# A recurrent-state mixing layer with gated convolution branch and output projections

A Trainium2 kernel in Tile, and a series of changes to it. Each change is traced through the code, then its result is given.

Sixteen-step `gemm` calls on PE project the scaled input `xn` into PSUM, and each `tick()` between steps advances generators that hold the rest of the work. For each of eight channel groups, `wkv` builds scaled operands `ar` and `bk`, inverts small triangular blocks on DVE and carries a state through eight chunks of 64 tokens in `suv` and `sf`. `conv` applies a 31-tap filter to the gated product `u` and sums the results into `csum`, while `samples` handles the eight single-token columns. PE issues in code order throughout and DVE does so while `order` is open; the waits for data come from tracked reads, writes and tile releases. Intermediate results pass through DRAM tiles such as `oa_d`, `c_d` and `gb_d` before the final projections.

## The inputs

The reference program's inputs, by name, type and shape:

~~~text
x_prompt: float32 [1, 512, 2048]
x_sample: float32 [8, 1, 2048]
state_shift: float32 [1, 8, 3200]
state_wkv: float32 [1, 8, 16, 64, 64]
state_conv: float32 [1, 8, 30, 1024]
p_prompt: float32 [1, 1, 512, 256]
p_sample: float32 [1, 8, 1, 256]
norm_g: float32 [1, 2048]
w_in: float32 [1, 2048, 11392]
shift_mu: float32 [1, 3200]
w0: float32 [1, 1024]
w_lora_b: float32 [1, 64, 1024]
a0: float32 [1, 1024]
a_lora_b: float32 [1, 64, 1024]
k_k: float32 [1, 1024]
k_a: float32 [1, 1024]
r_k: float32 [1, 16, 64]
lnx_g: float32 [1, 1024]
lnx_b: float32 [1, 1024]
w_proj_a: float32 [1, 1024, 2048]
conv_w: float32 [1, 31, 1024]
conv_b: float32 [1, 1024]
cln_g: float32 [1, 1024]
cln_b: float32 [1, 1024]
w_proj_b: float32 [1, 1024, 2048]
w_out: float32 [1, 2048, 2048]
w_ple: float32 [1, 256, 2048]
w_ple_gate: float32 [1, 2048, 2048]
final_g: float32 [2048]
~~~

## The kernel

This version passes the check below. Parts that the changes do not touch are left out, as marked.

~~~python
import math
from contextlib import ExitStack
import numpy as np
import concourse.bass as bass
import concourse.tile as tile
from concourse import mybir
F32 = mybir.dt.float32
F32R = mybir.dt.float32r
AF = mybir.ActivationFunctionType
ALU = mybir.AluOpType
AX = mybir.AxisListType
PSUM = bass.MemoryType.PSUM
DRAM = bass.MemoryType.DRAM
P = 128
T = 520
NPR = 512
NS = 8
HF = T // 2
KD = 16
NCH = 8
CDEC = math.exp(-0.5)
RMS_EPS = 1e-6
LN_EPS = 1e-5
GN_EPS = 64e-5
WB, AHEAD, LAST, WARM = 4, 3, 12, 14
O_MU, O_W0, O_A0, O_KK, O_KA, O_RK, O_LG, O_LB = 0, 25, 33, 41, 49, 57, 65, 73
O_CW, O_CB, O_CG, O_CBB, O_FG, N_PRM = 81, 329, 337, 345, 353, 369
C_ID, C_GM, C_RM, C_TT, N_CST = 0, 128, 320, 576, 832
GROUPS = ([range(2 * _g, 2 * _g + 2) for _g in range(8)],
          [range(0, 1), range(12, 13), range(1, 4), range(4, 8), range(13, 16), range(8, 12)])
ON_POOL = ((1, 5, 9, 13), (12, 13, 14, 15))
M_R, M_K, M_V, M_L, M_GA, M_GLA, M_GLB, M_GB, M_SA, M_SB = 0, 8, 16, 24, 25, 33, 41, 49, 57, 73
TILES = [M_L]
# ... lines 34 to 37 left out
ROOM = -1
LAG = 1.0
class Paced:
    def __init__(self, engine, charge):
        self.engine, self.charge = engine, charge
    def __getattr__(self, name):
        f = getattr(self.engine, name)
        def call(*args, **kw):
            self.charge(name, max(math.prod(x.shape[1:]) for x in (*args, *kw.values()) if hasattr(x, "shape")))
            return f(*args, **kw)
        return call
def body(nc, tc, a):
    with ExitStack() as es:
        es.enter_context(tc.manual_schedule(engines={mybir.EngineType.PE}))
        pool = lambda name, **k: es.enter_context(tc.tile_pool(name=name, **k))
# ... lines 53 to 58 left out
        def dtile(name, shape):
            return dr.tile(shape, F32, name=name, tag=name)
# ... lines 61 to 70 left out
        def work(us):
            clock["dve"] = max(clock["dve"], clock["pe"]) + us
        def pe_work(name, n):
            clock["pe"] += 0.13 if n > 32 else 0.04
# ... lines 75 to 77 left out
        def tt(eng, out, x, y, op):
            eng.tensor_tensor(out, x, y, op=op)
        def split(x, hi, lo):
            behind.append(act(hi, x, AF.Copy))
            tt(vec, lo, x, hi.bitcast(F32), ALU.subtract)
# ... lines 83 to 97 left out
        def load():
            n = len(loaded)
            if n >= late:
                loaded.append([])
                for k in (0, 4):
                    w = xp.tile([P, T], F32, name="wx", tag="x")[:, :NPR].rearrange("p (k m) -> p k m", m=P)
# ... lines 104 to 106 left out
            w = wp.tile([P, 8, P], F32, name="w", bufs=2)
# ... lines 108 to 110 left out
        def prepare():
            n = len(ready)
            ready.append([])
            for w in loaded[n]:
                wh = wp.tile([P, 4, P], F32R, name="wh", bufs=WB)
                wl = wp.tile([P, 4, P], F32R, name="wl", bufs=WB)
                for k in ((slice(0, 1), slice(1, 4)) if n == 0 and not ready[n] else (slice(0, 4),)):
                    behind.append(act(wh[:, k], w[:, k], AF.Copy))
                    lows.append((wl[:, k], w[:, k], wh[:, k].bitcast(F32)))
                ready[n].append((wh, wl))
                yield 2
        def prepares():
            while len(ready) < len(seq):
                while len(loaded) < min(len(ready) + (5 if len(ready) > late - 3 else 2 if len(ready) > 1 else 1), len(seq)):
                    load()
                yield from prepare()
        lows = []
        def lower():
            while lows:
                tt(vec, *lows.pop(0), ALU.subtract)
        stream = prepares()
        used, now = [0], [None, None]
        gens = []
        def start(g, first=False):
            gens.append([0, g, False, {True: 0, False: 1}.get(first, first)])
            gens.sort(key=lambda e: e[3])
        def tick():
            for e in list(gens):
                if e[0] > 0:
                    e[0] -= 1
                    continue
                if e[2] and clock["dve"] > clock["pe"] + LAG:
                    continue
                try:
                    n = next(e[1])
                except StopIteration:
                    gens.remove(e)
                    continue
                e[0], e[2] = (0, True) if n == ROOM else ((n or 1) - 1, False)
# ... lines 150 to 167 left out
        def gemm(nk, xs, hs=(0, 1)):
            o = pm.tile([P, 2, 512], F32, name="mm")
            for k in range(nk):
                step(k, nk, xs[k], [o[:, h, :HF] for h in range(2)], hs)
                tick()
            return o[:, :, :HF] if len(hs) == 2 else o[:, hs[0], :HF]
        def drain():
            while gens:
                clock["pe"] += 0.72
                tick()
        def half(h):
            return slice(64 * h, 64 * h + 64)
        def quarter(i):
            return slice(32 * i, 32 * i + 32)
        v2 = lambda ap: ap.rearrange("p (h t) -> p h t", h=2)
        eps = cp.tile([P, 4], F32, name="eps")
# ... lines 184 to 186 left out
        prm = cp.tile([P, N_PRM], F32, name="prm")
        col = lambda o, i: prm[:, o + i:o + i + 1]
        nsh = cp.tile([P, 25, 9], F32, name="nsh")
        bvs = cp.tile([P, 8, NS], F32, name="bvs")
        sls = cp.tile([P, 8, NS], F32, name="sls")
        tw2 = cp.tile([P, 2, T], F32R, name="tw2")
        rs = cp.tile([P, T], F32, name="rs")
        zero = cp.tile([P, HF], mybir.dt.bfloat16, name="zero")
        vec.memset(zero, 0.0)
        o = pa.tile([P, 512], F32, name="aux", tag="aux")
# ... lines 197 to 199 left out
        sx = sxs.enter_context(tc.tile_pool(name="sx", bufs=1))
        xn, xts = [], []
        def take(k):
            x = sx.tile([P, T + 1], F32, name="x", bufs=16)
            dma(out=x, in_=a["xT"][k])
            xh = xp.tile([P, T], F32R, name="xh", tag="x")
            xl = xp.tile([P, T], F32R, name="xl", tag="x")
            act(xh, x[:, :T], AF.Copy, scale=x[:, T:])
            vec.scalar_tensor_tensor(xl, x[:, :T], x[:, T:], xh.bitcast(F32), op0=ALU.mult, op1=ALU.subtract)
            xn.append((xh, xl))
            xts.append(x[:, :T])
# ... lines 211 to 216 left out
        cst = cp.tile([P, N_CST], F32, name="cst")
        sums = sx.tile([P, 3, P], F32, name="sums")
        muss = cp.tile([P, 25, NS], F32, name="muss")
# ... lines 220 to 223 left out
        def constants():
            dma(out=sums, in_=a["cst"][:, N_CST:].rearrange("p (a b) -> p a b", a=3))
            dma(out=prm, in_=a["prm"])
            dma(out=muss, in_=a["ssT"])
            dma(out=cst, in_=a["cst"][:, :N_CST])
        cr = cp.tile([P, 3, P], F32R, name="cr")
        bdr, cenr, oner = cr[:, 0, :], cr[:, 1, :], cr[:, 2, :]
        omu = cp.tile([P, 25], F32, name="omu")
        oka = cp.tile([P, 8], F32, name="oka")
        def aux(name="aux"):
            return pa.tile([P, 512], F32, name=name, tag="aux")
        def colsum(lhsT, hi, lo, n):
            out = []
            step = n if n <= 512 else HF
            for h in range(0, n, step):
                o = aux()
                pe.matmul(o[:, :step], lhsT=lhsT, rhs=hi[:, h:h + step], start=True, stop=False)
                pe.matmul(o[:, :step], lhsT=lhsT, rhs=lo[:, h:h + step], start=False, stop=True)
                out.append((h, step, o))
            return out
        sqs = []
        def square(k):
            sq = sx.tile([P, T], F32, name="sq", bufs=4)
            with tc.issue_after(behind[1].ins) if k == 0 else ExitStack():
                act(sq, xts[k], AF.Square)
            if k:
                tt(vec, sqs[0], sqs[0], sq, ALU.add)
            sqs.append(sq)
        kqs = ExitStack()
        kq = kqs.enter_context(tc.tile_pool(name="kq", bufs=1, side="right", reuse_waits="tile"))
        first = [pm.tile([P, 2, 512], F32, name="mm") for _ in range(2)] + [[aux(), aux()] for _ in range(2)]
        for k in range(KD):
# ... lines 256 to 259 left out
            if k == 12:
                gps.tensor_scalar(omu, prm[:, O_MU:O_MU + 25], -1.0, 1.0, op0=ALU.mult, op1=ALU.add)
                gps.tensor_scalar(oka, prm[:, O_KA:O_KA + 8], -1.0, 1.0, op0=ALU.mult, op1=ALU.add)
                tt(gps, muss, muss, prm[:, O_MU:O_MU + 25].unsqueeze(2).to_broadcast([P, 25, NS]), ALU.mult)
                act(cr, sums, AF.Copy)
            square(k)
            for m in range(4):
                step(k, KD, xn[k], [first[m][h][:, :HF] if m > 1 else first[m][:, h, :HF] for h in range(2)], (0, 1))
        raw = kq.tile([P, NCH, P], F32, name="bkt").rearrange("p c x -> p (c x)")[:, :T]
        act(v2(raw), first[0][:, :, :HF], AF.Copy)
        for i, n, o in ((0, 252, first[3][0]), (252, 252, first[3][1]), (504, 16, first[2][0])):
            o = o[:, HF:HF + n]
            pe.matmul(o, lhsT=sums[:, 2, :], rhs=sqs[0][:, i:i + n], start=True, stop=True)
            act(rs[:, i:i + n], o, AF.Sqrt, scale=1.0 / 2048, bias=eps[:, 0:1])
            vec.reciprocal(rs[:, i:i + n], rs[:, i:i + n])
        o_lora, o_k0 = v2(raw), first[1][:, :, :HF]
        sxs.close()
        order = ExitStack()
        order.enter_context(tc.manual_schedule(engines={mybir.EngineType.DVE}))
        gs = ExitStack()
        gp = gs.enter_context(tc.tile_pool(name="gp", bufs=14, reuse_waits="tile"))
        kp = gs.enter_context(tc.tile_pool(name="kp", bufs=1, reuse_waits="tile"))
        def gt(name):
            return gp.tile([P, T], F32, name=name, tag="g")
        def parts(x, n=T):
            hi = gp.tile([P, T], F32R, name="hi", tag="g")[:, :n]
            lo = gp.tile([P, T], F32R, name="lo", tag="g")[:, :n]
            act(hi, x, AF.Copy)
            yield 2
            tt(vec, lo, x, hi.bitcast(F32), ALU.subtract)
            return hi, lo
        def et(name):
            return kp.tile([P, T], F32, name=name, tag="e", bufs=4)
        def scaled(o):
            p = et("p")
            if isinstance(o, list):
                for h in range(2):
                    tt(vec, v2(p)[:, h], o[h][:, :HF], v2(rs)[:, h], ALU.mult)
            else:
                tt(vec, v2(p), o, v2(rs), ALU.mult)
            return p
        def shifted(m, o, out, box, name):
            p = scaled(o)
            q = et("q")
            act(q[:, 1:T], p[:, 0:T - 1], AF.Copy, scale=col(O_MU, m))
            gps.tensor_copy(nsh[:, m, :], p[:, 511:520])
            gps.memset(q[:, 0:1], 0.0)
            gps.tensor_copy(q[:, NPR:T], muss[:, m, :])
            def last():
                yield 4
                vec.scalar_tensor_tensor(out, p, omu[:, m:m + 1], q, op0=ALU.mult, op1=ALU.add)
                box[name] = out
            start(last(), first=True)
        def silu(o, out):
            p = scaled(o)
            s = et("sg")
            act(s, p, AF.Sigmoid)
            tt(gps, out, p, s, ALU.mult)
        def lowrank():
            while "tw" not in flag:
                yield 1
            tw = flag["tw"]
            act(tw[0:64, :], tw[0:64, :], AF.Tanh)
            yield 3
            for i, x in enumerate((yield from parts(tw))):
                for j in range(2):
                    act(tw2[half(i), j, :], x[half(j), :].bitcast(F32), AF.Copy)
            flag["low"] = True
        ttb = kq.tile([P, NCH, P], F32, name="ttb")
        nbrs = [kq.tile([P, NCH, P], F32, name=f"nbr{i}") for i in range(2)]
        for x in (ttb, *nbrs):
            gps.memset(x, 0.0)
        flag = {"samples": 0, "out": -1, "inv": -1, "done": -1, "loop": -1, "conv": 0, "yp": None, "merged": False}
        def firsts(box):
            for m, o, nm in ((M_L, o_lora, "tw"), (M_K, o_k0, "k"), (M_R, first[2], "r"), (M_V, first[3], "v")):
                if nm == "tw":
                    shifted(m, o, gt(nm), flag, nm)
                else:
                    shifted(m, o, gt(nm), box, nm)
                yield 5
            start(lowrank(), first=True)
        def wkv(p, box):
            ch = lambda x: x[:, :NPR].rearrange("p (c t) -> p c t", t=64)
            lor = kq.tile([P, 2, P], F32, name="lor")
            dma(out=lor, in_=a["lora"][:, :, p * P:(p + 1) * P])
            while "k" not in box:
                yield 1
            k = box["k"]
            kk = gt("kk")
            act(kk, k, AF.Copy, scale=col(O_KK, p))
            sq = gt("sq")
            act(sq, kk, AF.Square)
            yield 2
            sh, sl_ = yield from parts(sq)
            lorh = kq.tile([P, 2, P], F32R, name="lorh")
            lorl = kq.tile([P, 2, P], F32R, name="lorl")
# ... lines 356 to 384 left out
            vec.scalar_tensor_tensor(kk, kk, -1.0, rn, op0=ALU.mult, op1=ALU.mult)
            yield ROOM
            sp = kq.tile([P, 6, NS], F32, name="sp", bufs=2)
            ep = gt("ep").rearrange("p (c t) -> p c t", t=65)
            act(ep[:, :, 1:65], cs[:, :NPR].rearrange("p (c t) -> p c t", t=64), AF.Exp, scale=-CDEC)
            em = cs
            act(em[:, :NPR], cs[:, :NPR], AF.Exp, scale=CDEC)
            act(sp[:, 0, :], sg[:, NPR:], AF.Exp, scale=-CDEC)
            gps.memset(ep[:, :, 0:1], 1.0)
            b = gt("b")
            vec.scalar_tensor_tensor(b, kk, -1.0, av, op0=ALU.mult, op1=ALU.mult)
            kf = av
            act(kf, av, AF.Identity, scale=col(O_KA, p), bias=oka[:, p:p + 1])
            yield 3
            tt(vec, kf, kf, k, ALU.mult)
            yield 1
            while "r" not in box:
                yield 1
            r = box["r"]
            yield ROOM
            while p > 1 and flag["out"] < p - 2:
                yield 1
            rk = gt("rk")
            vec.scalar_tensor_tensor(rk, r, col(O_RK, p), kf, op0=ALU.mult, op1=ALU.mult)
            yield 2
            rh, rl = yield from parts(rk)
            while "v" not in box or flag["loop"] < p - 1:
                yield 1
            v = box["v"]
            bv = gt("bv")
            yield 5
            for h, n, o in colsum(bdr, rh, rl, T):
                tt(vec, bv[:, h:h + n], o[:, :n], v[:, h:h + n], ALU.mult)
            gps.tensor_copy(bvs[:, p, :], bv[:, NPR:])
            act(bv[:, :NPR], bv[:, :NPR], AF.Identity, bias=col(O_LB, p))
            ar = [kq.tile([P, NCH, 2, 64], F32, name=f"ar{h}", bufs=2) for h in range(2)]
            bk = kq.tile([P, NCH, 2, 64], F32, name="bk")
            for h in range(2):
                s = half(h)
                yield ROOM
                tt(vec, ar[h][s, :, h, :], ch(kk)[s], ep[s, :, 0:64], ALU.mult)
                yield ROOM
                tt(vec, ar[h][s, :, 1 - h, :], ch(r)[s], ep[s, :, 1:65], ALU.mult)
                yield ROOM
                tt(vec, bk[s, :, h, :], ch(b)[s], ch(em)[s], ALU.mult)
                yield ROOM
                tt(vec, bk[s, :, 1 - h, :], ch(kf)[s], ch(em)[s], ALU.mult)
            for i, x in enumerate((kk, b, kf, r, v)):
                vec.tensor_copy(sp[:, 1 + i, :], x[:, NPR:])
            yield 4
            nba = kq.tile([P, NCH, 64], F32, name="nba")
            nbr = nbrs[p % 2]
            f2 = lambda x: x.rearrange("p c a t -> p c (a t)")
            for c0 in (0, 4):
                os = [aux().rearrange("p (c x) -> p c x", x=P) for _ in range(2)]
                for c in range(4):
                    for h in range(2):
                        pe.matmul(os[h][:, c, :], lhsT=bk[half(h), c0 + c].rearrange("p a t -> p (a t)"),
                                         rhs=ar[h][half(h), c0 + c].rearrange("p a t -> p (a t)"), start=True, stop=True)
                yield 1
                for h in range(2):
                    s, u, o = half(h), half(1 - h), os[h]
                    mk = lambda s, i, n: gmask[s, i:i + n].unsqueeze(1).to_broadcast([64, 4, n])
                    tt(vec, nba[s, c0:c0 + 4], o[s, :, h * 64:h * 64 + 64], mk(s, 0, 64), ALU.mult)
                    i = 64 * (1 - h)
                    tt(vec, nbr[s, c0:c0 + 4, h * 64:h * 64 + 64], o[s, :, i:i + 64], mk(s, 64, 64), ALU.mult)
                    tt(vec, f2(ar[h][u, c0:c0 + 4]), o[u], mk(u, 64 * h, P), ALU.mult)
                    yield ROOM
            nd = dr.tile([2, NCH, 2, 32, 32], F32, name="nd", tag="nd", bufs=2)
            td = dr.tile([2, NCH, 2, 32, 32], F32, name="td", tag="td", bufs=2)
# ... lines 455 to 459 left out
            pe.transpose(o[:48, :P], sp.rearrange("p a b -> p (a b)"), ident)
            st = kq.tile([48, P], F32, name="st")
            act(st, o[:48, :P], AF.Copy)
            dma(out=sv_d.rearrange("v b c -> (v b) c")[:, p * P:(p + 1) * P], in_=st)
            bh = bk.rearrange("p c a t -> p c (a t)")
            epl = kq.tile([P, NCH], F32, name="epl", bufs=2)
            act(epl, ep[:, :, 64], AF.Copy)
            ni = kq.tile([P, 32, 32], F32, name="ni")
            for g in range(4):
                dma(out=ni[g * 32:(g + 1) * 32], in_=nd.rearrange("h c e s t -> (h c e) s t"))
            yield 14
            vec.memset(ni.rearrange("p s t -> p (s t)")[:, 0::33], 1.0)
            ti = kq.tile([P, 8, 32], F32, name="ti")
            act(ti.rearrange("p i t -> p (i t)"), ttinit, AF.Copy)
            yield 3
            for t in range(30, -1, -1):
                tm = kq.tile([P, 8, 32], F32, name="tm")
                tt(vec, tm[:, :, t:], ti[:, :, t:], ni[:, t:t + 1, t:].to_broadcast([P, 8, 32 - t]), ALU.mult)
                vec.tensor_reduce(ti[:, :, t], tm[:, :, t:], axis=AX.X, op=ALU.add)
                yield ROOM
            flag["inv"] = p
            for g in range(4):
                dma(out=td.rearrange("h c e i t -> (h c e) i t")[:, g * 8:(g + 1) * 8, :], in_=ti[g * 32:(g + 1) * 32])
            dtt = kq.tile([P, NCH, 32], F32, name="dtt")
            for h in range(2):
                for e in range(2):
                    dma(out=dtt[h * 64 + e * 32:h * 64 + e * 32 + 32], in_=td[h, :, e].rearrange("c t i -> t c i"))
            yield 18
            dt = kq.tile([P, NCH, 32], F32, name="dt")
            vec.transpose(dt, dtt)
            yield 4
            o = aux().rearrange("p (c x) -> p c x", x=64)
            for c in range(NCH):
                for h in range(2):
                    x, y = quarter(2 * h), quarter(2 * h + 1)
                    pe.matmul(o[y, c, 0:32], lhsT=nba[x, c, 32:64], rhs=dtt[x, c, :], start=True, stop=True)
            yt = kq.tile([P, NCH, 32], F32, name="yt")
            for h in range(2):
                y = quarter(2 * h + 1)
                act(yt[y], o[y, :, 0:32], AF.Copy)
            yield 4
            while flag["done"] < p - 1:
                yield 1
            flag["loop"] = p
            ly = 5 if p == 7 else 4
            if p == 7:
                start(rest(), 3)
            o = aux().rearrange("p (c x) -> p c x", x=64)
            for c in range(NCH):
                for h in range(2):
                    x, y = quarter(2 * h), quarter(2 * h + 1)
                    pe.matmul(o[x, c, 0:32], lhsT=yt[y, c, :], rhs=dt[y, c, :], start=True, stop=True)
            for q in map(quarter, range(4)):
                act(ttb[q, :, q], dt[q], AF.Copy)
            for h in range(2):
                act(ttb[h * 64:h * 64 + 32, :, h * 64 + 32:h * 64 + 64], o[h * 64:h * 64 + 32, :, 0:32], AF.Copy)
            yield 2
            suv = kq.tile([P, 2, NCH, 64], F32, name="suv")
# ... lines 518 to 520 left out
            for e in range(2):
                for h in range(2):
                    act(suv[half(1 - h), h, e::2], o[half(e), :, h * 64:h * 64 + 64], AF.Copy)
            gps.memset(suv[0:64, 0, 0, :], 0.0)
            gps.memset(suv[64:128, 1, 0, :], 0.0)
            yield 6
            bkt = kq.tile([P, NCH, P], F32, name="bkt")
            for c0 in (0, 4):
                o = aux().rearrange("p (c x) -> p c x", x=P)
                for c in range(4):
                    pe.transpose(o[:, c, :], bh[:, c0 + c, :], ident)
                act(bkt[:, c0:c0 + 4, :], o, AF.Copy)
            yield 7
            oc = aux("oc").rearrange("p (c x) -> p c x", x=64)
            sf = kq.tile([P, 64], F32, name="sf")
            for c in range(NCH):
                x = aux().rearrange("p (c x) -> p c x", x=64)
                for h in range(2):
                    pe.matmul(x[half(h), 0, :], lhsT=ar[h][:, c, h, :], rhs=suv[:, h, c, :], start=True, stop=True)
                for h in range(2):
                    pe.matmul(oc[half(h), c, :], lhsT=ar[h][:, c, 1 - h, :], rhs=suv[:, h, c, :], start=True, stop=False)
                xs = kq.tile([P, 64], F32, name="xs", bufs=2)
                act(xs, x[:, 0, :], AF.Copy)
                yield ly
                pe.matmul(x[:, 2, :], lhsT=ttb[:, c, :], rhs=xs, start=True, stop=True)
                for h in range(2):
                    act(suv[half(h), h, c, :], x[half(h), 2, :], AF.Copy)
                yield ly
                for h in range(2):
                    pe.matmul(x[half(h), 3, :], lhsT=bkt[:, c, h * 64:h * 64 + 64], rhs=suv[:, h, c, :], start=True, stop=True)
                for h in range(2):
                    pe.matmul(oc[half(h), c, :], lhsT=nbr[:, c, h * 64:h * 64 + 64], rhs=suv[:, h, c, :], start=False, stop=True)
                for h in range(2) if c + 1 < NCH else ():
                    s = half(h)
                    if c:
                        vec.scalar_tensor_tensor(suv[s, h, c + 1, :], x[s, 3, :], epl[s, c:c + 1], sf[s], op0=ALU.mult, op1=ALU.add)
                    else:
                        vec.tensor_scalar(suv[s, h, 1, :], x[s, 3, :], epl[s, 0:1], None, op0=ALU.mult)
                for h in range(2) if c + 1 < NCH else ():
                    act(sf[half(h)], suv[half(h), h, c + 1, :], AF.Copy, scale=epl[half(h), c + 1:c + 2])
                if c + 1 == NCH:
                    vec.scalar_tensor_tensor(sf, x[:, 3, :], epl[:, c:c + 1], sf, op0=ALU.mult, op1=ALU.add)
                yield ly
            flag["done"] = p
            dma(out=a["wkv_p"][p], in_=sf)
            bc = lambda x: x.unsqueeze(2).to_broadcast([P, NCH, 64])
            o1 = gt("o1")[:, :NPR].rearrange("p (c x) -> p c x", x=64)
            m = kq.tile([P, 2, NCH], F32, name="m")
            yield 1
            vec.tensor_reduce(m[:, 0], oc, axis=AX.X, op=ALU.add)
            act(m[:, 0], m[:, 0], AF.Copy, scale=1.0 / 64)
            yield 2
            tt(vec, o1, oc, bc(m[:, 0]), ALU.subtract)
            sq = gt("sq")[:, :NPR].rearrange("p (c x) -> p c x", x=64)
            act(sq, o1, AF.Square)
            yield 3
            yield ROOM
            vec.tensor_reduce(m[:, 1], sq, axis=AX.X, op=ALU.add)
            act(m[:, 1], m[:, 1], AF.Sqrt, scale=1.0 / 64, bias=eps[:, 2:3])
            yield 4
            vec.reciprocal(m[:, 1], m[:, 1])
            on = gt("on")[:, :NPR].rearrange("p (c x) -> p c x", x=P)
            for h in range(2):
                for e in range(2):
                    tt(vec, on[half(e), :, h * 64:h * 64 + 64], o1[half(h), e::2, :],
                       m[half(h), 1, e::2].unsqueeze(2).to_broadcast([64, 4, 64]), ALU.mult)
                yield ROOM
            yield 5
            ot = aux()
            for c in range(4):
                pe.transpose(ot[:, c * P:(c + 1) * P], on[:, c, :], ident)
            og = bv[:, :NPR]
            sl = box["sl"]
            yield 1
            vec.scalar_tensor_tensor(og, ot, col(O_LG, p), bv[:, :NPR], op0=ALU.mult, op1=ALU.add)
            tt(vec, og, og, sl[:, :NPR], ALU.mult)
            dma(out=oa_d[p, :, 0:NPR], in_=og)
            flag["out"] = p
        def gnorm(o, og, n):
            oh, ol = yield from parts(o, n)
            yield 3
            (_, _, oc), = colsum(cenr, oh, ol, n)
            sq = gt("sq")[:, :n]
            act(sq, oc[:, :n], AF.Square)
            yield 2
            sh, sl = yield from parts(sq, n)
            yield 4
            (_, _, va), = colsum(bdr, sh, sl, n)
            act(sq, va[:, :n], AF.Sqrt, scale=1.0 / 64, bias=eps[:, 2:3])
            yield 4
            vec.reciprocal(sq, sq)
            tt(vec, og, oc[:, :n], sq, ALU.mult)
            yield 2
        csum = kp.tile([P, T], F32, name="csum")
        def conv(i, u):
            yield 8
            sc = kp.tile([P, NS, 31], F32, name="sc")
            dma(out=sc[:, :, 0:30], in_=a["scT"][:, i])
            gps.tensor_copy(sc[:, :, 30], u[:, NPR:])
            dma(out=a["conv_s"][:, i], in_=sc[:, :, 1:31])
            dma(out=a["conv_p"][:, i], in_=u[:, NPR - 30:NPR])
            while flag["conv"] < i:
                yield 1
            c = kp.tile([P, T], F32, name="c")
            cw = prm[:, O_CW + 31 * i:O_CW + 31 * i + 31]
            tm = et("tm")[:, :NS * 31].rearrange("p (b k) -> p b k", k=31)
            yield 5
            yield ROOM
            tt(vec, tm, sc, cw.unsqueeze(1).to_broadcast([P, NS, 31]), ALU.mult)
            vec.tensor_reduce(c[:, NPR:], tm, axis=AX.X, op=ALU.add)
            act(c[:, NPR:], c[:, NPR:], AF.Identity, bias=col(O_CB, i))
            act(c[:, :NPR], u[:, :NPR], AF.Identity, scale=cw[:, 30:31], bias=col(O_CB, i))
            while flag["inv"] < i:
                yield 1
            yield 2
            for k in range(30):
                d = 30 - k
                vec.scalar_tensor_tensor(c[:, d:NPR], u[:, 0:NPR - d], cw[:, k:k + 1], c[:, d:NPR], op0=ALU.mult, op1=ALU.add)
                yield ROOM
            dma(out=c_d[i], in_=c)
            if i == 0:
                act(csum, c, AF.Copy)
            else:
                tt(vec, csum, csum, c, ALU.add)
            flag["conv"] += 1
        def merge(j):
            p = scaled(gemm(16, xn))
            act(p, p, AF.Sigmoid)
            dma(out=(sga_d[j] if j < 16 else sgb_d[j - 16]), in_=p)
        def sample(sv, bc8, oso, i0s):
            nxt = None
            for i0 in i0s:
                s0 = nxt
                for i in ((i0,) if s0 is None else ()) + ((i0 + 16,) if i0 + 16 in i0s else ()):
                    nxt = gp.tile([P, 8, 64], F32, name="s0", tag="g")
                    dma(out=nxt, in_=a["swkv"][:, i:i + 8, :])
                    s0 = s0 or nxt
                t1 = gp.tile([P, 8, 64], F32, name="t1", tag="g")
                t2 = gp.tile([P, 8, 64], F32, name="t2", tag="g")
                sa = kp.tile([P, 8], F32, name="sa", bufs=2)
                if i0 < 16:
                    yield 8
                tt(gps, t1, s0, bc8(1), ALU.mult)
                yield ROOM
                tt(gps, t2, sv[:, 5, i0:i0 + 8].unsqueeze(2).to_broadcast([P, 8, 64]), bc8(3), ALU.mult)
                yield 3
# ... lines 667 to 677 left out
                yield 1
                tt(gps, t2, s0, bc8(4), ALU.mult)
                yield 5
                yield ROOM
                vec.tensor_reduce(oso[:, i0:i0 + 8], t2, axis=AX.X, op=ALU.add)
            flag["samples"] += 1
        def samples():
            sv = gp.tile([P, 6, 64], F32, name="sv", tag="g")
            dma(out=sv, in_=sv_d.rearrange("v b (h j) -> (b h) v j", j=64))
            oso = kp.tile([P, 64], F32, name="oso")
            bc8 = lambda i: sv[:, i, :].unsqueeze(1).to_broadcast([P, 8, 64])
            for i in (0, 8):
                start(sample(sv, bc8, oso, range(i, 64, 16)), 3)
                yield 4
            while flag["samples"] < 2:
                yield 1
            yield 4
            dma(out=os_d.rearrange("b (h i) -> (b h) i", i=64), in_=oso)
            ost = [gp.tile([NS, 512], F32, name="ost", tag="g") for _ in range(2)]
            for h in range(2):
                dma(out=ost[h], in_=os_d[:, h * 512:(h + 1) * 512])
            yield 14
            o = aux()
            for p in range(8):
                pe.transpose(o[:, p * NS:(p + 1) * NS], ost[p // 4][:, p % 4 * P:(p % 4 + 1) * P], ident[:NS, :NS])
            og = gt("ogs")[:, :64]
            yield from gnorm(o[:, :64], og, 64)
            oa = og.rearrange("p (a b) -> p a b", b=NS)
            bc = lambda off: prm[:, off:off + 8].unsqueeze(2).to_broadcast([P, 8, NS])
            yield ROOM
            tt(vec, oa, oa, bc(O_LG), ALU.mult)
            tt(vec, oa, oa, bc(O_LB), ALU.add)
            tt(vec, oa, oa, bvs, ALU.add)
            tt(vec, oa, oa, sls, ALU.mult)
            dma(out=oa_d[:, :, NPR:].rearrange("a p b -> p a b"), in_=oa)
        cbs, yb = [], []
        def lnorm():
            ch, cl = yield from parts(csum)
            for i in range(4):
                c = gt("c")
# ... lines 718 to 723 left out
            yield 3
            vs = None
            for i in range(8):
                c = cbs[i]
                yield ROOM
                tt(vec, c, c, mean, ALU.subtract)
                sq = et("sq")
                act(sq, c, AF.Square)
                if i < 4:
                    x = gt("c")
                    dma(out=x, in_=c_d[i + 4])
                    cbs.append(x)
                yield 3
                if vs is None:
                    vs = sq
                else:
                    yield ROOM
                    tt(vec, vs, vs, sq, ALU.add)
            yield 1
            vh, vl = yield from parts(vs)
            yield 4
            rl = mean
            for h, n, o in colsum(oner, vh, vl, T):
                act(rl[:, h:h + n], o[:, :n], AF.Sqrt, scale=1.0 / 1024, bias=eps[:, 1:2])
            yield 5
            for h in range(0, T, 130):
                vec.reciprocal(rl[:, h:h + 130], rl[:, h:h + 130])
                yield ROOM
            while not flag["merged"]:
                yield 1
            prev = None
            for i in range(9):
                if i < 8:
                    c = cbs[i]
                    g = et("gb")
                    dma(out=g, in_=gb_d[i])
                    yield ROOM
                    tt(vec, c, c, rl, ALU.mult)
                    act(c, c, AF.Identity, scale=col(O_CG, i), bias=col(O_CBB, i))
                    s = et("sg")
                    act(s, c, AF.Sigmoid)
# ... lines 765 to 774 left out
        def reload():
            while flag["yp"] is None:
                yield 1
            xs = []
            for i in range(9):
                if i < 8:
                    xs.append(gt("y"))
                    dma(out=xs[i], in_=oa_d[i])
                if i:
                    ya.append((yield from hlp(flag["yp"], xs[i - 1], "y")))
                yield 3
        def rest():
            yield 12
            yield from samples()
            start(reload(), 2)
            while flag["conv"] < 8:
                yield 1
            yield from lnorm()
        mj = 0
        for p in range(8):
            box = {}
            start(wkv(p, box))
            if p == 0:
                start(firsts(box), first=True)
            else:
                for m0, nm in ((M_K, "k"), (M_R, "r"), (M_V, "v")):
                    shifted(m0 + p, gemm(16, xn), gt(nm), box, nm)
            o = gemm(16, xn)
            sl = gt("sl")
            silu(o, sl)
            box["sl"] = sl
            gps.tensor_copy(sls[:, p, :], sl[:, NPR:])
            s = scaled(gemm(16, xn))
            act(s, s, AF.Sigmoid)
            tt(gps, s, s, rs, ALU.mult)
            o = gemm(16, xn)
            assert flag["conv"] >= p - 1, (p, flag)
            u = kp.tile([P, T], F32, name="u", bufs=2)
            tt(vec, v2(u), o, v2(s), ALU.mult)
            start(conv(p, u), 2)
            o = gemm(16, xn)
            s = et("gb")
            silu(o, s)
            dma(out=gb_d[p], in_=s)
            for _ in range(2):
                merge(mj)
                mj += 1
        dma(out=a["shift"], in_=nsh)
        while flag["done"] < 7:
            merge(mj)
            mj += 1
        kqs.close()
        yp = flag["yp"] = pool("yp", bufs=16, side="right", reuse_waits="tile")
        def hl(pl, x, tag):
            hi = pl.tile([P, T], F32R, name="hi", tag=tag)
            lo = pl.tile([P, T], F32R, name="lo", tag=tag)
            split(x, hi, lo)
            return hi, lo
        def hlp(pl, x, tag):
            hi = pl.tile([P, T], F32R, name="hi", tag=tag)
            lo = pl.tile([P, T], F32R, name="lo", tag=tag)
            act(hi, x, AF.Copy)
            yield 2
            yield ROOM
            tt(vec, lo, x, hi.bitcast(F32), ALU.subtract)
            return hi, lo
        while mj < 32:
            merge(mj)
            mj += 1
        flag["merged"] = True
        while len(ya) < 8:
            clock["pe"] += 0.72
            tick()
        for j in range(KD):
            s1 = gt("s1")
            dma(out=s1, in_=sga_d[j])
            tt(vec, v2(s1), gemm(8, ya), v2(s1), ALU.mult)
            dma(out=sga_d[j], in_=s1)
        drain()
        order.close()
        gs.close()
        gs = ExitStack()
        g2 = gs.enter_context(tc.tile_pool(name="g2", bufs=16, reuse_waits="tile"))
        sp2 = gs.enter_context(tc.tile_pool(name="sp2", bufs=8, reuse_waits="tile"))
        def st(name):
            return sp2.tile([P, T], F32, name=name, tag="s")
        ms = []
        for j in range(KD):
# ... lines 863 to 865 left out
            tt(vec, v2(s2), gemm(8, yb), v2(s2), ALU.mult)
            tt(gps, s1, s1, s2, ALU.add)
            ms.append(hl(xp, s1, "x") if j < 8 else hl(g2, s1, "m"))
        hsp = []
# ... lines 870 to 874 left out
        gs.close()
        hp = pool("hp", bufs=4, reuse_waits="tile")
        sp3 = pool("sp3", bufs=8, reuse_waits="tile")
        def st(name):
            return sp3.tile([P, T], F32, name=name, tag="s")
# ... lines 880 to 884 left out
        one = sp3.tile([P, P], F32, name="one", bufs=1)
        vec.memset(one, 1.0)
        acc, rf = st("acc"), st("rf")
        h2 = [hp.tile([P, 4, T], F32, name="h2") for _ in range(4)]
# ... lines 889 to 972 left out
SHAPES = {"y": (KD, P, T), "shift": (P, 25, 9), "wkv_p": (8, P, 64), "conv_p": (P, 8, 30),
          "wkv_s": (P, 64, 64), "conv_s": (P, 8, NS, 30)}
def gather(r):
    c = np.ascontiguousarray
    y = np.asarray(r["y"]).reshape(2048, T).T
    sh = np.asarray(r["shift"]).transpose(2, 1, 0).reshape(9, 3200)
    return (c(y[:NPR])[None], c(y[NPR:])[:, None],
            c(sh[0:1])[None],
            c(np.asarray(r["wkv_p"]).reshape(16, 64, 64).transpose(0, 2, 1))[None, None],
            c(np.asarray(r["conv_p"]).transpose(2, 1, 0).reshape(30, 1024))[None, None],
            c(sh[1:9])[None],
            np.asarray(r["wkv_s"]).reshape(1, NS, 16, 64, 64),
            c(np.asarray(r["conv_s"]).transpose(2, 3, 1, 0).reshape(NS, 30, 1024))[None])
def kernel(**inputs):
    import concourse.bacc as bacc
    from concourse.bass_utils import run_bass_kernel_spmd
    arrays = arrange({k: np.asarray(v) for k, v in inputs.items()})
    nc = bacc.Bacc("TRN2", target_bir_lowering=False, num_devices=1)
    a = {k: nc.dram_tensor("in_" + k, v.shape, F32, kind="ExternalInput").ap() for k, v in arrays.items()}
    for k, s in SHAPES.items():
        a[k] = nc.dram_tensor("out_" + k, s, F32, kind="ExternalOutput").ap()
    with tile.TileContext(nc) as tc:
        body(nc, tc, a)
    r = run_bass_kernel_spmd(nc, [{"in_" + k: v for k, v in arrays.items()}], core_ids=[0])
    return gather({k: r.results[0]["out_" + k] for k in SHAPES})
~~~

## The check

Each version is built for the chip and then run in the instruction-level simulator with its race detector on. The run must end, and the outputs must be finite and agree with the reference within bounds. A version can fail by a data race (a PSUM bank conflict among them), a semaphore race, a deadlock, NaN or inf, wrong values, a read of memory that it has not written, or a refusal by the build. The simulator fills memory that was never written with NaN and refuses most reads of bytes that still belong to an earlier tile. Tile gives a tile its slot at its first write; tiles of one tag take their slots in the order in which the code first writes them, while other ready work may be reordered; a deadlock over slots is found when the kernel is built.

## Change 1, to the kernel above

~~~diff
--- before.py
+++ after.py
@@ -463,7 +463,8 @@
             dma(out=sv_d.rearrange("v b c -> (v b) c")[:, p * P:(p + 1) * P], in_=st)
             bh = bk.rearrange("p c a t -> p c (a t)")
             epl = kq.tile([P, NCH], F32, name="epl", bufs=2)
-            act(epl, ep[:, :, 64], AF.Copy)
+            gps.tensor_copy(epl, ep[:, :, 64])
+            tt(gps, bh, bh, ep[:, :, 64:65].to_broadcast([P, NCH, P]), ALU.mult)
             ni = kq.tile([P, 32, 32], F32, name="ni")
             for g in range(4):
                 dma(out=ni[g * 32:(g + 1) * 32], in_=nd.rearrange("h c e s t -> (h c e) s t"))
~~~

The change copies `epl` on GpSimd and multiplies `bh`, the view of `bk`, in place by the last column of `ep` for each chunk. Two things are to be checked: whether the in-place write falls after the matmuls that read `bk` and before the transposes into `bkt`, and whether the chunk's decay enters `suv` and `sf` exactly once through `bkt` and `epl` together.

`bk` is read on PE as `lhsT=bk[half(h), c0 + c]` in the loop that fills `os`, printed ahead of the new product. The write to `bh` is a write after those reads, so GpSimd waits for them. `pe.transpose(o[:, c, :], bh[:, c0 + c, :], ident)` stands later and reads what was written, so `bkt` holds the scaled operand. That order holds.

`bk` carries `b` and `kf` times `em`, which is Exp of `CDEC` times `cs`; `ep[:, c, 64]` is Exp of the opposite sign at the chunk's last token. Call it E. One factor E gives that token weight 1. The rows of `x[half(h), 3, :]` are channels, so each row now contains E already.

`epl` is still E. `vec.scalar_tensor_tensor(suv[s, h, c + 1, :], x[s, 3, :], epl[s, c:c + 1], sf[s], op0=ALU.mult, op1=ALU.add)` multiplies by it again, as do the line for chunk 0 and the final one into `sf`. With K the unscaled product and S the state, E·S + E²·K replaces E·(S + K). `wkv_p` receives this `sf`, and `oc` reads this `suv`.

Verdict: it gives wrong values.

Result: the version gave wrong values.

~~~text
output 0 (1, 512, 2048): relative error 1.349e-01 (under 2e-2 is asked for); farthest at (0, 257, 1007): 3.695643901824951 for -4.991987228393555
output 1 (8, 1, 2048): relative error 5.390e-06 (under 2e-2 is asked for); farthest at (5, 0, 1034): -0.032358717173337936 for -0.03213655948638916
output 2 (1, 1, 3200): relative error 2.432e-06 (under 2e-2 is asked for); farthest at (0, 0, 612): -10.40463924407959 for -10.404684066772461
output 3 (1, 1, 16, 64, 64): relative error 5.295e-01 (under 2e-2 is asked for); farthest at (0, 0, 10, 39, 59): -25.47390365600586 for -89.90365600585938
output 4 (1, 1, 30, 1024): relative error 3.171e-06 (under 2e-2 is asked for); farthest at (0, 0, 28, 498): -9.380329132080078 for -9.380419731140137
[cut]
~~~

## Change 2, to the kernel above

~~~diff
--- before.py
+++ after.py
@@ -624,9 +624,8 @@
             c = kp.tile([P, T], F32, name="c")
             cw = prm[:, O_CW + 31 * i:O_CW + 31 * i + 31]
             tm = et("tm")[:, :NS * 31].rearrange("p (b k) -> p b k", k=31)
+            tt(gps, tm, sc, cw.unsqueeze(1).to_broadcast([P, NS, 31]), ALU.mult)
             yield 5
-            yield ROOM
-            tt(vec, tm, sc, cw.unsqueeze(1).to_broadcast([P, NS, 31]), ALU.mult)
             vec.tensor_reduce(c[:, NPR:], tm, axis=AX.X, op=ALU.add)
             act(c[:, NPR:], c[:, NPR:], AF.Identity, bias=col(O_CB, i))
             act(c[:, :NPR], u[:, :NPR], AF.Identity, scale=cw[:, 30:31], bias=col(O_CB, i))
@@ -639,9 +638,9 @@
                 yield ROOM
             dma(out=c_d[i], in_=c)
             if i == 0:
-                act(csum, c, AF.Copy)
+                gps.tensor_scalar(csum, c, 1.0, 0.0, op0=ALU.mult, op1=ALU.add)
             else:
-                tt(vec, csum, csum, c, ALU.add)
+                tt(gps, csum, csum, c, ALU.add)
             flag["conv"] += 1
         def merge(j):
             p = scaled(gemm(16, xn))
~~~

The change moves the `tm` product in `conv` to GpSimd ahead of `yield 5`, and moves the `csum` copy and additions to GpSimd. Two things are to be checked: whether the four slots of tag "e" suffice for tiles written between the `tm` product and its `tensor_reduce`, and whether GpSimd's read of `c` into `csum` finishes before the single slot of `c` is rewritten.

`tm` is now held from GpSimd's product to `vec.tensor_reduce(c[:, NPR:], tm, axis=AX.X, op=ALU.add)`, five ticks later. `while flag["conv"] < i` admits one `conv` to this stretch. A `gemm(16, xn)` spans 16 ticks, so the stretch meets at most one boundary of the main sequence. The largest boundary, the `silu` into `gb`, first writes `p`, `sg` and `gb`: with `tm`, four slots. `shifted` writes `p` and `q`, which `last()` reads after `yield 4`; the gate's `s` is read by the next `tt` into `u`. Tag "e" has four slots, and those reads come before the next boundary writes to the tag, so no write ahead of the reduction needs the slot of `tm`.

`c` has one slot, released only after all its accessors, the DMA to `c_d` and GpSimd's read. The next `conv` first writes `c` in its `tensor_reduce`, which waits for that release. GpSimd's addition needs only the finished `c` and the earlier `csum`, so the wait ends. `c` times 1.0 plus 0.0 is `c`. All operands are in SBUF; the Trainium skill's PSUM page bars GpSimd from PSUM.

Verdict: it passes the check.

Result: the version passed the check.

## Change 3, to the kernel above

~~~diff
--- before.py
+++ after.py
@@ -416,19 +416,16 @@
             for h, n, o in colsum(bdr, rh, rl, T):
                 tt(vec, bv[:, h:h + n], o[:, :n], v[:, h:h + n], ALU.mult)
             gps.tensor_copy(bvs[:, p, :], bv[:, NPR:])
-            act(bv[:, :NPR], bv[:, :NPR], AF.Identity, bias=col(O_LB, p))
             ar = [kq.tile([P, NCH, 2, 64], F32, name=f"ar{h}", bufs=2) for h in range(2)]
             bk = kq.tile([P, NCH, 2, 64], F32, name="bk")
             for h in range(2):
                 s = half(h)
                 yield ROOM
                 tt(vec, ar[h][s, :, h, :], ch(kk)[s], ep[s, :, 0:64], ALU.mult)
-                yield ROOM
-                tt(vec, ar[h][s, :, 1 - h, :], ch(r)[s], ep[s, :, 1:65], ALU.mult)
+                tt(gps, ar[h][s, :, 1 - h, :], ch(r)[s], ep[s, :, 1:65], ALU.mult)
                 yield ROOM
                 tt(vec, bk[s, :, h, :], ch(b)[s], ch(em)[s], ALU.mult)
-                yield ROOM
-                tt(vec, bk[s, :, 1 - h, :], ch(kf)[s], ch(em)[s], ALU.mult)
+                tt(gps, bk[s, :, 1 - h, :], ch(kf)[s], ch(em)[s], ALU.mult)
             for i, x in enumerate((kk, b, kf, r, v)):
                 vec.tensor_copy(sp[:, 1 + i, :], x[:, NPR:])
             yield 4
~~~

The change moves one product for each half of `ar` and `bk` to GpSimd, drops two yields there, and deletes the `act` that adds `col(O_LB, p)` to `bv[:, :NPR]`. Two things are to be checked: whether the matmuls that read `ar` and `bk` wait for the GpSimd writes, and whether `og` for the first `NPR` columns still receives the `O_LB` term.

The two `tt(gps, ...)` lines write rows `half(h)` of `ar[h][s, :, 1 - h, :]` and `bk[s, :, 1 - h, :]`. The matmuls with `lhsT=bk[half(h), c0 + c]` and `rhs=ar[h][half(h), c0 + c]` come later in code and read those bytes, so each waits for GpSimd's write as well as DVE's. Sources and destinations are SBUF tiles, which GpSimd can reach, and the two dropped yields only move later instructions to earlier ticks. The operands are complete when PE reads them.

`bv` is the column sum from `colsum(bdr, rh, rl, T)` times `v`. The deleted `act` added `col(O_LB, p)` to its first 512 columns. `ot` is the transpose of `on`, which is `o1` times a reciprocal deviation and has no bias in it. `og` is then `ot` times `col(O_LG, p)` plus `bv[:, :NPR]`, and is multiplied by `sl`.

Each of the 512 token columns of all eight groups is therefore short by `O_LB` times `sl`. `oa_d[p, :, 0:NPR]` takes it to `reload` and `gemm(8, ya)`, so the prompt rows of `y` are wrong. The eight sample columns keep `bc(O_LB)` in `samples`.

Verdict: it gives wrong values.

Result: the version gave wrong values.

~~~text
output 0 (1, 512, 2048): relative error 4.992e-02 (under 2e-2 is asked for); farthest at (0, 55, 986): -10.694965362548828 for -9.009451866149902
output 1 (8, 1, 2048): relative error 5.390e-06 (under 2e-2 is asked for); farthest at (5, 0, 1034): -0.032358717173337936 for -0.03213655948638916
output 2 (1, 1, 3200): relative error 2.432e-06 (under 2e-2 is asked for); farthest at (0, 0, 612): -10.40463924407959 for -10.404684066772461
output 3 (1, 1, 16, 64, 64): relative error 8.777e-06 (under 2e-2 is asked for); farthest at (0, 0, 0, 18, 19): -114.85511779785156 for -114.856689453125
output 4 (1, 1, 30, 1024): relative error 3.171e-06 (under 2e-2 is asked for); farthest at (0, 0, 28, 498): -9.380329132080078 for -9.380419731140137
[cut]
~~~
